# A change to a kernel

A Trainium2 kernel in raw Bass. Each change is traced through the code before it is run; then its result is given, and at the end why.

## The inputs

From the reference program:

~~~python
D_MODEL = 1024
BATCH = 1
SEQ = 256
DEPTH = 1
HEAD_DIM = 64
BRANCH_WIDTH = D_MODEL // 2
N_BRANCHES = 4
N_HEADS = BRANCH_WIDTH // HEAD_DIM
SSM_HEADS = N_HEADS
SSM_GROUPS = 2
SSM_STATE = 128
SSM_CONV = 4
SSM_CHUNK = 256
SSM_BC = SSM_GROUPS * SSM_STATE
SSM_CONV_DIM = BRANCH_WIDTH + 2 * SSM_BC
MOBA_BLOCK = 256
MOBA_TOPK = 3
MOBA_Q_CHUNK = 64
FOX_Q_BLOCK = 128
SWA_WINDOW = 128
SWA_KV_HEADS = 2
REL_BUCKETS = 32
REL_MAX_EXACT = REL_BUCKETS // 2
REL_MAX_DISTANCE = 1024
N_BIAS_HEADS = 2 * N_HEADS
D_FF = 256 * math.ceil(8 * D_MODEL / 3 / 256)
NORM_EPS = 1e-6
SPLIT_SIZES = (
    BRANCH_WIDTH,
    SSM_CONV_DIM,
    SSM_HEADS,
    3 * BRANCH_WIDTH,
    3 * BRANCH_WIDTH,
    N_HEADS,
    BRANCH_WIDTH,
    2 * SWA_KV_HEADS * HEAD_DIM,
    N_BRANCHES * D_MODEL,
)
D_IN_PROJ = sum(SPLIT_SIZES)
SPLIT_POINTS = [int(v) for v in np.cumsum(SPLIT_SIZES)[:-1]]
D_CONV = 1024
CONV_WIDTH = 31
RWKV_HEAD = 64
RWKV_HEADS = D_MODEL // RWKV_HEAD
def setup_inputs(seed=0):
    out = dict(first_inputs(seed))
    for name, value in second_inputs(seed + 1).items():
        if name != "x":
            out[name + "_2"] = value
    return out
def setup_inputs(seed=0):
    import zlib
    import numpy as np
    out = dict(_drawn_inputs(seed))
    spreads = {}
    factors = {'conv_b': 4.322,
     'sinks': 4.054,
     'ada_b_2': 8.0,
     'conv_b_2': 8.0,
     'conv_ln_g_2': 6.812,
     'conv_ln_b_2': 64.0,
     'rwkv_w2_2': 8.0,
     'rwkv_a0_2': 8.0,
     'rwkv_k_k_2': 18.558,
     'rwkv_k_a_2': 6.25,
     'rwkv_gn_g_2': 4.464,
     'rwkv_gn_b_2': 59.559}
    for name, (base, spread) in spreads.items():
        noise = np.random.default_rng([zlib.crc32(name.encode()), seed]).standard_normal(out[name].shape)
        drawn = base * np.exp(spread * noise) if base else spread * noise
        out[name] = jnp.asarray(drawn.astype(out[name].dtype))
    for name, factor in factors.items():
        out[name] = (out[name] * factor).astype(out[name].dtype)
    return out
~~~

## The kernel

This version passes the check below. Parts that the changes do not touch are left out, as marked.

~~~python
import math
from contextlib import ExitStack
import numpy as np
import concourse.bass as bass
from concourse import mybir
F32 = mybir.dt.float32
ACT = mybir.ActivationFunctionType
ALU = mybir.AluOpType
AX = mybir.AxisListType
T = 256
D = 1024
P = 128
# ... lines 13 to 15 left out
HD = 64
NH = W // HD
PAIRS = NH // 2
N_BR = 4
# ... lines 20 to 26 left out
R_PAIRS = D // P
CHUNK = 64
# ... lines 29 to 38 left out
def columns(*fields):
    at, out = 0, {}
# ... lines 41 to 50 left out
CCOL, NCCOL = columns(("ident", P), ("flip", P), ("upper", P), ("ones", P), ("upper2", P),
# ... lines 52 to 56 left out
NFIRST = CCOL["first"]
def shape_constants():
# ... lines 59 to 69 left out
    put("first", (i == t) | (i == t - 1) & (t % 2 == 1))
    for l in range(1, LEVELS):
        n = 1 << l
        at = CCOL["within"] + (l - 1) * CHUNK
        c[:, at:at + CHUNK] = (i == t) | (i // (2 * n) == t // (2 * n)) & (t // n % 2 == 0) & (i // n % 2 == 1)
# ... lines 75 to 85 left out
    gmask = np.zeros((2 * NH, 3 * P))
    gmask[:, dist < 0] = NEG
    gmask[NH:2 * NH, dist >= SWA_WINDOW] = NEG
    put("gmask", gmask)
# ... lines 90 to 97 stand in the diff
    def __init__(self, sem, by=1):
        self.sem, self.by, self.n, self.value = sem, by, 0, {}
    def step(self, name):
        self.n += self.by
        assert self.value.get(name, self.n) == self.n, name
        self.value[name] = self.n
        return self.sem, self.by
    def upto(self, name):
        return self.sem, self.value.get(name, 1)
# ... lines 107 to 112 left out
def build(nc, a, out):
    with ExitStack() as ctx:
# ... lines 115 to 120 left out
        in_slot = [tally(f"loads_into_slot{n}", 16) for n in range(N_SLOTS)]
# ... lines 122 to 134 left out
        bank = [ctx.enter_context(nc.psum_tensor(f"bank{n}", [P, 512], F32)) for n in range(8)]
        slots = sb("slots", P, N_SLOTS, D)
        slot = [slots[:, n, :] for n in range(N_SLOTS)]
        hT = sb("hT", P, KT, T)
# ... lines 139 to 148 left out
        th = sb("th", P, T)
# ... lines 150 to 156 left out
        def view3(ap, n):
            return ap.rearrange("p (a b) -> p a b", b=n)
# ... lines 159 to 167 left out
        def carve(*shape, rows=P):
            n = int(np.prod(shape))
            v = arena[0:rows, used[0]:used[0] + n]
            used[0] += n
            assert used[0] <= ARENA, used[0]
            if len(shape) == 2:
                v = v.rearrange("p (a b) -> p a b", a=shape[0])
            elif len(shape) == 3:
                v = v.rearrange("p (a b c) -> p a b c", a=shape[0], b=shape[1])
            return v
# ... lines 178 to 231 left out
        DOWN = FF_TILES // 2
        LATE = DOWN - 5
        BY_PRODUCT = DOWN - 3
# ... lines 235 to 252 left out
        def tokens(t):
            return slice(t * P, (t + 1) * P)
        def columns_half(h):
            return slice(h * 512, (h + 1) * 512)
# ... lines 257 to 267 left out
        def down_sums(j):
            s = 8 + 2 * (j % 2)
            first = slot[9 if j == DOWN - 1 else s]
            second = late_t[j - LATE] if j >= LATE else slot[s + 1]
            return first[:, 0:512], first[:, 512:], second[:, 0:512], second[:, 512:]
        omu = small[:, 56:81]
        used[0] = 0
        YR, CU, OG, GC, GR = (carve(KT, T) for _ in range(5))
# ... lines 276 to 281 left out
        low = carve(T)
# ... lines 283 to 296 left out
        Nt, Xs, Gs = (carve(CHUNKS, CHUNK) for _ in range(3))
        Zs, Mt, tokV = ([carve(CHUNKS, CHUNK) for _ in range(2)] for _ in range(3))
        RBK, tokBK = ([carve(2 * CHUNKS, CHUNK) for _ in range(2)] for _ in range(2))
        Fs, Sd = carve(HD), carve(HD)
# ... lines 301 to 306 stand in the diff
        bt = [slot[9 + n // 2][:, n % 2 * 512:(n % 2 + 1) * 512].rearrange("p (k n) -> p k n", n=P) for n in range(4)]
        bs = [slot[11][:, 0:512], slot[11][:, 512:], adaA[:, 2 * D:2 * D + 512]]
        def own_gates(j, n):
            at, far = 3 * KT * T + j * T + n * P, KT * T + (P if n == 0 else -P)
            return arena[:, at:at + 2 * far].rearrange("p (a b) -> p a b", a=2)[:, :, 0:P]
# ... lines 312 to 320 left out
        cv2 = hT
        ytok = hT[:, :, :].rearrange("p k n -> p (k n)").rearrange("p (t d) -> p t d", t=TT)
        NW = 17
        BQ, BK, BV, CV, CQ, CK, DQ, XS, ZS = range(9)
        SLICE = (0, 1, 2, 5, 3, 4, 6, 7, 8)
        S = {b + str(hh): (bank[n][:, 0:P], bank[n][:, P:3 * P]) for b, hh, n in (("b", 0, 2), ("b", 1, 6), ("c", 0, 3), ("c", 1, 7), ("d", 0, 4))}
# ... lines 327 to 331 left out
        NR = 9
        R_, K_, V_, VAL, GATE, OGP, ROG, GCP, GRP = range(NR)
        LNSUM, LNVAR = NR, NR + 1
        LAST = R_PAIRS - 1
        NEXT, OWN = (VAL, GATE, K_, R_, V_), (OGP, ROG, GCP, GRP)
        ORDER = [(w, 0) for w in NEXT]
# ... lines 338 to 340 left out
        PLACE = {wq: n for n, wq in enumerate(ORDER)}
        def proj(w, q):
            return half(PLACE[w, q] % 2)
# ... lines 344 to 347 left out
        def gate_sums(i, n):
            free = [gates[:, k:k + 2, :] for k in range(16, 8 * N_BR, 2) if k >= 8 * (i + 1)]
# ... lines 350 to 359 left out
        def cst2_of(name, n=CHUNK, off=0):
            at = CCOL[name] - NFIRST + off
# ... lines 362 to 370 left out
        def flat(tile):
            return tile.rearrange("p c n -> p (c n)")
# ... lines 373 to 400 left out
        def pe_pre(e):
# ... lines 402 to 416 left out
            for n in range(4):
                e.wait_ge(*in_slot[n].upto(f"pre.w{n}"))
                project(e, half(n), slot[n], hT).then_inc(*pe.step(f"bc{n}"))
            e.wait_ge(*in_slot[4].upto("pre.w4"))
            project(e, half(4), slot[4], hT).then_inc(*pe.step("dk"))
# ... lines 422 to 450 left out
        def weigh_two(e, i, one, two):
            def parts(what, hh):
# ... lines 453 to 457 left out
                at = "bc".index(what) * P + hh * HD
# ... lines 459 to 468 left out
        def pe_heads(e, i):
            def gate_pair(n):
                even, odd = GATE_SLOTS[n]
                one, two = gate_banks(i)
                s2, s3, s4 = gate_sums(i, n)
                low, high = hT[:, 0:4, :], hT[:, 4:8, :]
# ... lines 475 to 492 left out
            def qk_pair(b):
                even, odd = QK_SLOTS[b]
                one, two = qk_banks(i)
                s2, s3, s4 = gate_sums(i - 1, "bc".index(b))
                low, high = hT[:, 0:4, :], hT[:, 4:8, :]
# ... lines 498 to 702 left out
        def pe_gate_up(e, n):
            g, u = raw_slots(n)
            one, two = (view3(bank[2 * (n % 2) + b][:, :], P) for b in range(2))
            s1, s2, s3, s4 = weight_sums(n)
            t1, t2, t3, t4 = ht
            low, high = hT[:, 0:4, :], hT[:, 4:8, :]
# ... lines 709 to 713 left out
            quarter_product(e, bank[4 + n % 2][:, 0:P], slot[g][:, 0:512], low[:, :, tokens(0)]).then_inc(*pe.step(f"pa.{n}"))
# ... lines 715 to 717 left out
            quarter_product(e, one[:, 1, :], s2, t2).then_inc(*pe.step(f"p26.{n}"))
# ... lines 719 to 776 left out
        def pe_norm34(e):
# ... lines 778 to 798 left out
            e.wait_ge(*in_slot[VAL].upto("rw%d.0" % VAL))
            half_project(e, proj(VAL, 0), slot[VAL], 0)
            e.wait_ge(*in_slot[GATE].upto("rw%d.0" % GATE))
            half_project(e, proj(GATE, 0), slot[GATE], 0)
            turn_tokens_of(e, "norm4", 6, 1)
            low_rank_half(1).then_inc(*pe.step("lora"))
            half_project(e, proj(VAL, 0), slot[VAL], 1).then_inc(*pe.step(f"p{VAL}.0"))
            half_project(e, proj(GATE, 0), slot[GATE], 1).then_inc(*pe.step(f"p{GATE}.0"))
# ... lines 807 to 823 left out
                    end = e.matmul(out[r, c, :], chunks(src)[r, c, :], by[r, :], start=True, stop=True)
            return end
        def read_out(e, n):
            if n >= 0:
# ... lines 828 to 833 stand in the diff
                    name = {VAL: "hv", GATE: "cth", R_: "own.r", K_: "own.k", V_: "own.v", GCP: "gc", GRP: "gr"}[w]
                    e.wait_ge(*act.upto(f"{name}.{q}"))
        def projection(e, w, q):
            n = PLACE[w, q]
            e.wait_ge(*in_slot[w].upto(f"rw{w}.{q}"))
            read_out(e, n - 2)
            for k in range(KT):
                end = e.matmul(proj(w, q), slot[w][:, k * P:(k + 1) * P], hT[:, k, :], start=k == 0, stop=k == KT - 1)
                if k == KT - 1:
                    end.then_inc(*pe.step(f"p{w}.{q}"))
# ... lines 844 to 849 stand in the diff
            first, second = (slot[w] for w in (GCP, GRP))
            parts = ((one, 0, first[:, 0:512], low[:, :, tokens(0)]), (one, 1, first[:, 512:], high[:, :, tokens(0)]), (one, 2, bs[0], bt[1]),
                     (two, 0, second[:, 0:512], bt[0]), (two, 1, bs[1], bt[2]), (two, 2, bs[2], high[:, :, tokens(1)]), (two, 3, second[:, 512:], bt[3]))
            for n, (out, at, w, rhs) in enumerate(parts):
                if n == 0:
                    e.wait_ge(*in_slot[GCP].upto(f"rw{GCP}.{q}"))
                    read_out(e, PLACE[GCP, q] - 2)
                if n == 2:
                    e.wait_ge(*dve.upto("bt4"))
                    e.wait_ge(*dve.upto(f"bs4.{q}"))
                if n == 3:
                    read_out(e, PLACE[GRP, q] - 2)
                for k in range(4):
                    end = e.matmul(out[:, at, :], w[:, k * P:(k + 1) * P], rhs[:, k, :], start=k == 0, stop=k == 3)
                    if k == 3 and n in (2, 6):
                        end.then_inc(*pe.step(f"b126.{q}" if n == 2 else f"p{GRP}.{q}"))
                    if k % 2:
                        yield
        def layer_sum(e, w, src):
            if w == LNSUM:
                e.wait_ge(*dve.upto(f"taps.{LAST}"))
            else:
                e.wait_ge(*act.upto("ln.sq"))
            read_out(e, PLACE[w, LAST] - 2)
            for k in range(KT):
                end = e.matmul(proj(w, LAST), ones, src[:, k, :], start=k == 0, stop=k == KT - 1)
                if k == KT - 1:
                    end.then_inc(*pe.step("ln.sum" if w == LNSUM else "ln.var"))
                yield
        EARLY = {0: (9, 2), 1: (10, 3), 2: (11, 4), 3: (3, 0), 4: (4, 1)}
        def early_output(e, m):
            s, b = EARLY[m]
            e.wait_ge(*in_slot[s].upto(f"wr{m}"))
            if m == 0:
                e.wait_ge(*dve.upto(f"Z5.{LAST}"))
                e.wait_ge(*dve.upto(f"YR.{LAST - 2}"))
            if m == 1:
                e.wait_ge(*act.upto(f"X4.{LAST}"))
            if m == 2:
                e.wait_ge(*act.upto(f"tok.{LAST}"))
            if m == 3:
                e.wait_ge(*dve.upto("ln.ms"))
                e.wait_ge(*act.upto(f"gr.{LAST}"))
            for k in range(KT - 2):
                e.matmul(half(b), slot[s][:, k * P:(k + 1) * P], YR[:, k, :], start=k == 0, stop=False)
                yield
        def pe_first(e):
            for _ in projection(e, K_, 0):
# ... lines 898 to 901 left out
            low_rank_mm(e, 0).then_inc(*pe.step("low.0"))
            for _ in projection(e, R_, 0):
# ... lines 904 to 910 left out
            for _ in projection(e, V_, 0):
                pass
        def behind(e, j):
# ... lines 914 to 921 stand in the diff
                yield from projection(e, ROG, j)
                yield from layer_sum(e, LNSUM, CU)
                yield from projection(e, GCP, j)
            else:
                yield from layer_sum(e, LNVAR, lnq)
                yield from projection(e, GRP, LAST)
                for m in range(3):
                    yield from early_output(e, m)
        def pe_rwkv(e, j):
            p = j - 1
            levels, chain, more = j < R_PAIRS, j > 0, j < LAST
            steps = behind(e, j)
            gaps = FILL_FIRST if j == 0 else FILL if more else FILL_LAST if levels else FILL_END
# ... lines 935 to 1040 left out
            if more:
                low_rank_mm(e, j + 1).then_inc(*pe.step(f"low.{j + 1}"))
# ... lines 1043 to 1108 left out
        OUT_Z = (6, 7, 8, 1, 9, 10, 11, 3)
        def last_product(e, m, j, c=slice(0, 512)):
            even, odd = mT[:, 2 * j, :], mT[:, 2 * j + 1, :]
            first, second = OUT_Z[2 * j], OUT_Z[2 * j + 1]
# ... lines 1113 to 1141 left out
        CONV_BANKS = [view3(bank[b][:, :], P) for b in (6, 7)]
        def conv_rows(n):
            return mT[:, 2 * n:2 * n + 2, :].rearrange("p a (t b) -> p (a t) b", b=P)
        def conv_pair(e, n):
            (even, _), (odd, _) = OUT_C[2 * n], OUT_C[2 * n + 1]
            one, two = CONV_BANKS
            s2, s3, s4 = cs[n % 2]
            low, high = CU[:, 0:4, :], CU[:, 4:8, :]
# ... lines 1150 to 1322 left out
        def act_squares(e, tag, t, src, rows, at, order=(0, 1)):
# ... lines 1324 to 1362 left out
        def act_norm34(e):
# ... lines 1364 to 1368 left out
            def scaled(t):
                e.wait_ge(*pe.upto(f"norm4.turn{2 * t}"))
                for k in range(4):
                    e.activation(hT[:, k, tokens(t)], turned(4 + 2 * t, k), ACT.Identity, bias=mod[:, k:k + 1],
                                 scale=gsg[:, k:k + 1]).then_inc(*act.step(f"norm4.s{k}.{t}"))
# ... lines 1374 to 1386 left out
        def act_low_rank(e, j):
            e.wait_ge(*pe.upto(f"low.{j}"))
            if j:
                e.wait_ge(*dve.upto(f"R.{j - 1}"))
            e.activation(lw, bank[4][:, 0:T], ACT.Tanh, scale=0.5).then_inc(*act.step(f"lw.tanh.{j}"))
            e.activation(aT, bank[4][:, T:2 * T], ACT.Tanh, bias=a0h[:, j:j + 1], scale=0.5).then_inc(*act.step(f"a.tanh.{j}"))
        def act_decays(e, j):
            e.wait_ge(*pe.upto(f"cw.{j}"))
            if j == 0:
                e.wait_ge(*pool.upto("ex.first"))
            e.activation(en, bank[4][:, 0:T], ACT.Exp, bias=mid[:, 0:1], scale=-1.0).then_inc(*act.step(f"en.{j}"))
            e.activation(eI, chunks(bank[4][:, 0:T]), ACT.Exp, bias=mid[:, 1:2]).then_inc(*act.step(f"ex.{j}"))
            e.activation(eT[:, j * CHUNKS:(j + 1) * CHUNKS], bank[4][:, CHUNK - 1:T:CHUNK], ACT.Exp).then_inc(*act.step(f"eT.{j}"))
        def act_keys(e, j):
            e.wait_ge(*dve.upto(f"sh.k.{j}"))
            e.activation(rn, kT, ACT.Square, scale=PC("k_k", j)).then_inc(*act.step(f"kk.sq.{j}"))
# ... lines 1403 to 1405 left out
        def act_a(e, j):
# ... lines 1407 to 1409 left out
            e.activation(t1, aT, ACT.Identity, bias=oka[:, j:j + 1], scale=kah[:, j:j + 1]).then_inc(*act.step(f"t1.{j}"))
# ... lines 1411 to 1415 left out
        def act_pad(e, n, w, j):
# ... lines 1417 to 1421 left out
            e.activation(pads[n][:, 1:], proj(w, j), ACT.Copy).then_inc(*act.step(f"pad.{n}.{j}"))
            m = j + 8 * "rkv".index(n)
            e.activation(XW[n], proj(w, j), ACT.Copy, scale=omu[:, m:m + 1]).then_inc(*act.step(f"own.{n}.{j}"))
        def act_value(e, q):
# ... lines 1426 to 1428 left out
            e.activation(hv, proj(VAL, q), ACT.Copy, scale=0.5).then_inc(*act.step(f"hv.{q}"))
        def act_gate(e, q):
# ... lines 1431 to 1433 left out
            e.activation(cth, proj(GATE, q), ACT.Tanh, scale=0.5).then_inc(*act.step(f"cth.{q}"))
        def act_output(e, j):
# ... lines 1436 to 1438 left out
            e.activation(Oc, half(6), ACT.Copy).then_inc(*act.step(f"Oc.{j}"))
            e.activation(osq, half(6), ACT.Square, scale=HD ** -0.5).then_inc(*act.step(f"osq.{j}"))
# ... lines 1441 to 1451 left out
        def act_rwkv(e, j):
            p = j - 1
            levels, chain, more, last = j < R_PAIRS, j > 0, j < LAST, j == LAST
            def inverted(l):
                e.wait_ge(*dve.upto(f"Z{l}.{j}"))
                e.activation(all_columns_of(Xs, 0, 2 ** l), columns_of(half(3), 0, 2 ** l), ACT.Copy).then_inc(*act.step(f"X{l}.{j}"))
            def faded(c):
                e.wait_ge(*dve.upto(f"St{c}.{p}"))
                e.activation(Sd, St[:, c - 1, :], ACT.Copy, scale=eT[:, p * CHUNKS + c:p * CHUNKS + c + 1]).then_inc(*act.step(f"Sd{c}.{p}"))
            def half_gate(w, to, name, q):
                e.wait_ge(*pe.upto(f"p{w}.{q}"))
                e.activation(to, proj(w, q), ACT.Tanh, scale=0.5).then_inc(*act.step(f"{name}.{q}"))
            if j == 0:
                act_value(e, 1)
            if levels:
                e.wait_ge(*pe.upto(f"N.{j}"))
                e.activation(Nt, chunks(bank[2][:, 0:T]), ACT.Copy).then_inc(*act.step(f"N.{j}"))
                e.activation(tokV[j % 2], chunks(bank[2][:, T:]), ACT.Copy).then_inc(*act.step(f"tokV.{j}"))
            if j == 0:
                act_gate(e, 1)
            if levels and chain:
                for w, to in (("gc", GC[:, p, :]), ("gr", GR[:, p, :])):
                    e.wait_ge(*dve.upto(f"bq1221.{p}"))
                    e.activation(to, to, ACT.Tanh, scale=0.5).then_inc(*act.step(f"{w}.{p}"))
# ... lines 1476 to 1481 left out
            if more:
# ... lines 1483 to 1487 left out
            if last:
                half_gate(OGP, OG[:, j, :], "og.th", j)
# ... lines 1490 to 1495 left out
            if levels:
                inverted(2)
            if more:
# ... lines 1499 to 1501 left out
            if last:
                half_gate(ROG, rg[j % 3], "rg.th", j)
            if levels:
# ... lines 1505 to 1508 left out
            if more:
                act_kk(e, j + 1)
            if 1 < j < R_PAIRS:
                act_group_norm(e, j - 2)
# ... lines 1513 to 1526 stand in the diff
                e.wait_ge(*dve.upto("ln.c1"))
                e.activation(lnq[:, 4:8, :], CU[:, 4:8, :], ACT.Square).then_inc(*act.step("ln.sq"))
            if levels and chain:
                act_output(e, p)
            if levels:
                if more:
                    e.wait_ge(*pe.upto(f"b126.{j}"))
                    e.activation(GC[:, j, P:], gate_banks_of(j)[0][:, 0, :], ACT.Copy).then_inc(*act.step(f"bp1.{j}"))
                else:
                    half_gate(GCP, GC[:, j, :], "gc", j)
                if more:
                    pass
            else:
                half_gate(GRP, GR[:, LAST, :], "gr", LAST)
                for k in range(4):
                    e.wait_ge(*dve.upto(f"ln.b{k}"))
                    e.activation(cv2[:, k, :], CU[:, k, :], ACT.Tanh, scale=0.5).then_inc(*act.step(f"ln.th{k}"))
                act_output(e, p)
        def act_out(e):
            for k in range(4, KT):
                e.wait_ge(*dve.upto(f"ln.b{k}"))
                e.activation(cv2[:, k, :], CU[:, k, :], ACT.Tanh, scale=0.5).then_inc(*act.step(f"ln.th{k}"))
# ... lines 1549 to 1551 left out
            def deviation(t):
                e.wait_ge(*dve.upto(f"norm5.ms{t}"))
                e.activation(sums[:, 6 + t:7 + t], sums[:, 6 + t:7 + t], ACT.Sqrt, scale=1.0 / D).then_inc(*act.step(f"norm5.sd{t}"))
            for n in range(KT // 2):
                e.wait_ge(*pe.upto(f"c126.{n}"))
                e.activation(conv_rows(n)[:, 1, :], CONV_BANKS[0][:, 0, :], ACT.Copy).then_inc(*act.step(f"cp1.{n}"))
# ... lines 1558 to 1560 left out
            e.activation(uz, bank[DOWN_BANK[1]][:, :], ACT.Copy).then_inc(*act.step("uz"))
# ... lines 1562 to 1570 left out
            e.activation(ytok[:, 1, 512:], ytok[:, 1, 512:], ACT.Copy, scale=sums[:, 9:10]).then_inc(*act.step("y1.1"))
# ... lines 1572 to 1582 left out
        def dve_norm1(e):
# ... lines 1584 to 1596 left out
            for k in range(0, KT, 2):
                e.wait_ge(*pe.upto(f"norm1.turn{k}"))
                e.tensor_scalar(hT[:, k, :], half(k % 4), PC("norm_mix", k), None, ALU.mult).then_inc(*dve.step(f"norm1.h{k}"))
# ... lines 1600 to 1610 left out
        def dve_pre(e):
# ... lines 1612 to 1625 left out
            e.tensor_tensor(v, ps_small, row[:, 0:2 * NH].unsqueeze(1).to_broadcast([P, TT, 2 * NH]), ALU.add).then_inc(*dve.step("sp.v0"))
# ... lines 1627 to 1662 left out
        def dve_heads(e, i):
# ... lines 1664 to 1684 left out
            def weights(hh):
# ... lines 1686 to 1689 left out
                for n, b in enumerate("bcd"):
                    for t in range(TT):
                        at, m = (0, P) if t == 0 else (P + 1, T)
# ... lines 1693 to 1716 left out
            def slice_sums(n):
                even, odd = GATE_SLOTS[n]
                s2, s3, s4 = gate_sums(i, n)
                a11, a12, a21, a22 = (slot[s][:, columns_half(h)] for s in (even, odd) for h in range(2))
# ... lines 1721 to 1748 left out
            def qk_sums(b, i):
                even, odd = QK_SLOTS[b]
                s2, s3, s4 = gate_sums(i - 1, "bc".index(b))
                a11, a12, a21, a22 = (slot[s][:, columns_half(h)] for s in (even, odd) for h in range(2))
# ... lines 1753 to 1976 left out
        def dve_first_sums(e, n):
            q, one = ffq[n % 2], view3(bank[2 * (n % 2)][:, :], P)
# ... lines 1979 to 2071 left out
        def dve_norm34(e):
            dve_block1_rows(e, 0)
            for t in range(TT):
# ... lines 2075 to 2080 left out
                first, last = (2 * t + h for h in order)
# ... lines 2082 to 2116 left out
            e.tensor_tensor(low, padz[:, 0:T], padz[:, 1:], ALU.subtract).then_inc(*dve.step("lora.d"))
# ... lines 2118 to 2122 left out
            e.tensor_copy(AL[HD:P, :], low[HD:P, :]).then_inc(*dve.step("AL"))
# ... lines 2124 to 2184 left out
        def group_norm(e, g):
# ... lines 2186 to 2190 left out
            e.tensor_tensor(YR[:, g, :], Oc, rg[g % 3], ALU.mult).then_inc(*dve.step(f"YR.{g}"))
        def dve_first(e):
# ... lines 2193 to 2208 left out
            quarter_sums(e, bt, "bt", (act.upto("norm4.s3.1"), dve.upto("norm4.s7.1"), pe.upto("lora")))
        def dve_rwkv(e, j):
            p, g = j - 1, j - 2
            levels, chain, more, last, end = j < R_PAIRS, j > 0, j < LAST, j == LAST, j == R_PAIRS
# ... lines 2213 to 2229 left out
            def turned(l):
                if l:
                    e.wait_ge(*pe.upto(f"XZ{l}.{j}"))
                    e.transpose(flat(Zs[j % 2]), half(3)).then_inc(*dve.step(f"Z{l}.{j}"))
                else:
                    e.wait_ge(*pool.upto(f"Z0.{j}"))
                    e.transpose(flat(Xs), flat(Zs[j % 2])).then_inc(*dve.step(f"X0.{j}"))
            def inverted(l):
                e.wait_ge(*pe.upto(f"XZ{l}.{j}"))
# ... lines 2239 to 2248 stand in the diff
                    e.wait_ge(*in_slot[GCP].upto(f"rw{GCP}.{j}"))
                    e.wait_ge(*in_slot[GRP].upto(f"rw{GRP}.{j}"))
                    e.tensor_tensor(bs[1], a11, a21, ALU.subtract).then_inc(*dve.step(f"bs3.{j}"))
                elif k == 1:
                    e.wait_ge(*dve.upto(f"bs3.{j}"))
                    e.tensor_tensor(a21, a21, a22, ALU.add).then_inc(*dve.step(f"bs1.{j}"))
                elif k == 2:
                    e.wait_ge(*dve.upto(f"bs1.{j}"))
                    e.tensor_tensor(bs[0], a21, a11, ALU.subtract).then_inc(*dve.step(f"bs2.{j}"))
                else:
                    e.wait_ge(*dve.upto(f"bs2.{j}"))
                    e.tensor_tensor(bs[2], a12, bs[0], ALU.subtract).then_inc(*dve.step(f"bs4.{j}"))
            def first_quarter(q):
                e.wait_ge(*act.upto(f"bp1.{q}"))
                e.tensor_tensor(own_gates(q, 0), GC[:, q, P:].unsqueeze(1).to_broadcast([P, 2, P]), gate_banks_of(q)[0][:, 1:3, :],
                                ALU.add).then_inc(*dve.step(f"bq11.{q}"))
            def other_quarters(q):
                two = gate_banks_of(q)[1]
                e.wait_ge(*pe.upto(f"p{GRP}.{q}"))
                e.wait_ge(*dve.upto(f"bq11.{q}"))
                e.tensor_tensor(own_gates(q, 1), GR[:, q, P:].unsqueeze(1).to_broadcast([P, 2, P]), two[:, 0:2, :],
# ... lines 2270 to 2276 left out
            if levels and chain:
# ... lines 2278 to 2284 left out
            if levels:
                e.wait_ge(*pe.upto(f"bonus.{j}"))
                e.tensor_tensor(bonus[j % 3], vT, half(5), ALU.mult).then_inc(*dve.step(f"bonus.{j}"))
                taps(e, j, *((14, 16) if not j else (18, 21) if more else (18, 20)))
                turned(0)
                taps(e, j, *((16, 18) if not j else (21, 27) if more else (20, 22)))
# ... lines 2291 to 2294 left out
            if levels:
# ... lines 2296 to 2299 left out
                taps(e, j, 18, 23)
            if levels:
                e.wait_ge(*pe.upto(f"M.{j}"))
# ... lines 2303 to 2310 stand in the diff
                join_taps(e, j)
                conv_input(e, j + 1)
                taps(e, j + 1, 0, 4)
            if end:
# ... lines 2315 to 2319 left out
            if levels:
                grown(2)
            if chain:
                state(2)
# ... lines 2324 to 2333 stand in the diff
                conv_input(e, j + 1)
                taps(e, j + 1, 0, 2)
            elif more:
                taps(e, j + 1, 4, 10)
            if more:
                operand_k(e, j + 1)
            if last:
                taps(e, j, 27, CONV2)
                join_taps(e, j)
                og_silu()
            if end:
                e.wait_ge(*pe.upto("ln.var"))
                e.tensor_scalar(rsc, proj(LNVAR, LAST), 1.0 / D, 1e-5, ALU.mult, ALU.add).then_inc(*dve.step("ln.ms"))
# ... lines 2347 to 2349 left out
            if levels:
# ... lines 2351 to 2356 left out
            if levels:
                e.wait_ge(*pe.upto(f"RBK.{j}"))
                e.tensor_tensor(RBK[j % 2], chunks(bank[5][:, :]), each(cst2_of("up"), 2 * CHUNKS), ALU.mult).then_inc(*dve.step(f"RBK.{j}"))
                turned(3)
            if more:
                shift(e, "r", j + 1)
# ... lines 2363 to 2368 stand in the diff
                e.wait_ge(*dve.upto("ln.rs"))
                layer_scale(e, 0, 4)
                layer_shift(e, 0, 2)
            if chain:
                state(3)
            if levels:
                grown(4)
            if chain:
                forced(3)
# ... lines 2378 to 2385 stand in the diff
                if not chain:
                    taps(e, j + 1, 6, 10)
            if 1 < j < R_PAIRS:
                group_norm_scale(e, g)
            if last:
                e.wait_ge(*pe.upto("ln.sum"))
                e.tensor_scalar(t1, proj(LNSUM, LAST), 1.0 / D, None, ALU.mult).then_inc(*dve.step("ln.mean"))
            if end:
                layer_shift(e, 2, 4)
                layer_scale(e, 4, 7)
            if chain:
                solved(3)
            if levels:
# ... lines 2399 to 2405 stand in the diff
                e.tensor_tensor(CU[:, 4:8, :], CU[:, 4:8, :], t1.unsqueeze(1).to_broadcast([P, 4, T]), ALU.subtract).then_inc(*dve.step("ln.c1"))
# ... lines 2407 to 2412 stand in the diff
            if end:
                layer_scale(e, 7, 8)
                layer_shift(e, 4, 8)
# ... lines 2416 to 2419 left out
        def conv_slice_sum(e, n, k):
            (even, _), (odd, _) = OUT_C[2 * n], OUT_C[2 * n + 1]
            s2, s3, s4 = cs[n % 2]
            a11, a12, a21, a22 = (slot[s][:, columns_half(h)] for s in (even, odd) for h in range(2))
            if k == 0:
# ... lines 2425 to 2428 left out
                e.tensor_tensor(s3, a11, a21, ALU.subtract).then_inc(*dve.step(f"cs3.{n}"))
            elif k == 1:
                e.wait_ge(*dve.upto(f"cs3.{n}"))
                e.tensor_tensor(a21, a21, a22, ALU.add).then_inc(*dve.step(f"cs1.{n}"))
            elif k == 2:
                e.wait_ge(*dve.upto(f"cs1.{n}"))
                e.tensor_tensor(s2, a21, a11, ALU.subtract).then_inc(*dve.step(f"cs2.{n}"))
            else:
                e.wait_ge(*dve.upto(f"cs2.{n}"))
                e.tensor_tensor(s4, a12, s2, ALU.subtract).then_inc(*dve.step(f"cs4.{n}"))
# ... lines 2439 to 2447 left out
        def layer_gate(e, lo, hi):
            for k in range(lo, hi):
                e.wait_ge(*act.upto(f"ln.th{k}"))
                e.scalar_tensor_tensor(out=CU[:, k, :], in0=cv2[:, k, :], scalar=1.0, in1=CU[:, k, :], op0=ALU.add, op1=ALU.mult).then_inc(*dve.step(f"ln.si{k}"))
            for k in range(lo, hi):
                e.wait_ge(*dve.upto(f"ln.si{k}"))
                e.tensor_tensor(CU[:, k, :], CU[:, k, :], OG[:, k, :], ALU.mult).then_inc(*dve.step(f"ln.y{k}"))
        def dve_out(e):
            def conv_out(n):
# ... lines 2457 to 2459 left out
                e.tensor_tensor(q[:, 1:3, :], q[:, 3:4, :].to_broadcast([P, 2, P]), two[:, 0:2, :], ALU.add).then_inc(*dve.step(f"cu43.{n}"))
# ... lines 2461 to 2660 left out
            e.tensor_tensor(Zs[j % 2], Nt, each(cst2_of("first")), ALU.mult).then_inc(*pool.step(f"Z0.{j}"))
# ... lines 2662 to 2664 left out
        def pool_last(e):
            for j in range(KT // 2):
                s, even, odd = mz[j], mT[:, 2 * j, :], mT[:, 2 * j + 1, :]
                first, second = OUT_Z[2 * j], OUT_Z[2 * j + 1]
# ... lines 2669 to 2675 left out
            for j in range(KT // 2):
                first, second = OUT_Z[2 * j], OUT_Z[2 * j + 1]
# ... lines 2678 to 2698 left out
        def load(e, n, src, name, rows=P, width=D):
            to = slot[n][0:rows, 0:width]
# ... lines 2701 to 2716 left out
        def sp_heads(e, i):
# ... lines 2718 to 2730 left out
            def head_load(n, i):
                last = {BQ: "qb", BK: "kb", CQ: "qc", CK: "kc", DQ: "g5734.1", BV: "vbc", CV: "vbc", XS: "g5734.3", ZS: "g5734.3"}
                first = {BQ: "bc0", BK: "bc1", BV: "bc2", CV: "bc3", CQ: "dk"}
# ... lines 2734 to 2737 left out
                elif n in first:
                    e.wait_ge(*pe.upto(first[n]))
# ... lines 2740 to 2742 left out
                for hh, r in enumerate(HEAD_ROWS):
                    src = a["w_heads"][(i // 2 + 2 * hh) * NW + SLICE[DQ], :, :]
                    e.dma_start(view3(slot[DQ], P)[:, :, r], view3(src, P)[:, :, HEAD_ROWS[i % 2]]).then_inc(
# ... lines 2746 to 2749 left out
            more = i < PAIRS - 1
# ... lines 2751 to 2794 left out
        def sp_mix(e):
            free = {0: f"q5734.b.{PAIRS - 1}", 1: f"q5734.b.{PAIRS - 1}", 2: f"vbc.{PAIRS - 1}", 3: f"vbc.{PAIRS - 1}"}
            for m in range(KT):
                for b in BRANCHES:
                    e.wait_ge(*pe.upto(f"br{b}.{m - 1}" if m else free[b]))
# ... lines 2800 to 2804 left out
        def sp_block2_constants(e, n):
            if n == 4:
                e.dma_start(grow, a["g_final"].to_broadcast([P, D])).then_inc(*in_g.step("g"))
# ... lines 2808 to 2823 left out
        def sp_ffn(e):
            free = (f"br0.{KT - 1}", f"br1.{KT - 1}", f"br2.{KT - 1}", f"br3.{KT - 1}")
            for n in range(FF_TILES):
                for h, what in enumerate("gu"):
# ... lines 2828 to 2832 left out
                    else:
                        e.wait_ge(*pe.upto(free[s] if n < PLAIN else f"u{n - 4}" if n < 4 + PLAIN else f"p5734.{n - 4}"))
                    load(e, s, a["w_gu"][2 * n + h, :, :], f"w{what}{n}")
                sp_block2_constants(e, n)
            for j in range(DOWN):
                e.wait_ge(*pe.upto(f"p5734.{FF_TILES - 4 + j}" if j < 4 else f"down{3 if j == DOWN - 1 else j - 4}"))
                for h, (to, loads) in enumerate(down_rows(j)):
                    e.dma_start(to, a["w_down"][(2 * j + h) * P:(2 * j + h + 1) * P, :]).then_inc(*loads.step(f"wd{2 * j + h}"))
                if j == DOWN - 2:
                    e.wait_ge(*pe.upto(f"down{LATE - 1}"))
                    load(e, N_SLOTS - 1, a["w_lora"], "wlora")
        def sp_rwkv(e):
            free = {R_: f"down{LATE}", K_: f"down{LATE}", VAL: f"down{BY_PRODUCT - 1}", V_: f"down{BY_PRODUCT - 1}",
                    GATE: "down.p1", ROG: "down.p1", GRP: "down.p5", OGP: "down.p3", GCP: "down.p3"}
            summed = {R_: LATE, K_: LATE, VAL: BY_PRODUCT - 1, V_: BY_PRODUCT - 1, GATE: BY_PRODUCT, ROG: DOWN - 2,
                      OGP: BY_PRODUCT, GCP: DOWN - 2}
            def load_projection(w, j):
                e.wait_ge(*pe.upto(f"p{GRP if w == GCP else w}.{j - 1}" if j else free[w]))
                if j == 0 and w in summed:
                    e.wait_ge(*dve.upto(f"wt3.{summed[w]}"))
                    e.wait_ge(*dve.upto(f"wt4.{summed[w]}"))
                load(e, w, a["w_rwkv"][j * NR + w, :, :], f"rw{w}.{j}")
            for w in (R_, K_, VAL, V_, GATE, ROG, GRP, OGP, GCP):
                load_projection(w, 0)
            for w in NEXT:
                load_projection(w, 1)
            for j in range(1, R_PAIRS):
                if j < LAST:
# ... lines 2861 to 2864 left out
        def sp_out(e):
# ... lines 2866 to 2869 left out
            e.wait_ge(*pe.upto(f"p{GRP}.{LAST - 1}"))
            for m in range(3):
                load_rwkv(m, EARLY[m][0])
            e.wait_ge(*pe.upto(f"p{VAL}.{LAST}"))
            load_rwkv(3, EARLY[3][0])
            e.wait_ge(*pe.upto(f"p{GATE}.{LAST}"))
            load_rwkv(4, EARLY[4][0])
            for m, before in enumerate((K_, R_, V_, OGP, ROG, GCP, GRP)):
                e.wait_ge(*pe.upto(f"p{before}.{LAST}"))
# ... lines 2879 to 2884 left out
            for k, before in enumerate(("c5734.2", "c5734.2", "c5734.3", "c5734.3", "r0", "r1", "r2", "r3")):
                e.wait_ge(*pe.upto(before))
                load(e, OUT_Z[k], a["w_out2"][:, :, k * P:(k + 1) * P].rearrange("n p c -> p n c"), f"wz{k}")
            for name, by in (("y0.0", dve), ("y0.1", dve), ("y1.1", act), ("y1.0", dve)):
                t, h = int(name[1]), int(name[3])
                e.wait_ge(*by.upto(name))
                e.dma_start(out[t * P:(t + 1) * P, columns_half(h)], ytok[:, t, columns_half(h)]).then_inc(*to_out.step(name))
# ... lines 2892 to 2989 left out
~~~

## The check

Each version is built for the chip and then run in the instruction-level simulator with its race detector on. The run must end, and the outputs must be finite and agree with the reference within bounds. A version can fail by a data race, a semaphore race, a deadlock, NaN or inf, wrong values, a read of memory that it has not written, or a refusal by the build. The simulator fills memory that was never written with NaN and refuses most reads of bytes that still belong to an earlier tile.

## Change 1, to the kernel above

~~~diff
--- before.py
+++ after.py
@@ -90,8 +90,8 @@
     put("cmask", np.where(r + q > P - 1, -NEG, 0.0))
     put("mid", np.tile(np.array([[-MID, MID, 64e-5]]), (P, 1)))
     return c
-FILL = (0, 12, 11, 12, 11, 13, 13)
-FILL_FIRST = (14, 9, 9, 10, 10, 10, 10)
+FILL = (0, 11, 11, 11, 11, 12, 12)
+FILL_FIRST = (13, 9, 9, 9, 9, 9, 10)
 FILL_LAST = (0, 6, 5, 5, 5, 5, 6)
 FILL_END = (0, 3, 3, 2, 3, 3, 3, 3, 3, 3, 3, 3, 2)
 class Tally:
@@ -301,6 +301,8 @@
         Us, St = carve(CHUNKS, HD), carve(CHUNKS - 1, HD)
         bonus, rg = ([carve(T) for _ in range(3)] for _ in range(2))
         Oc, osq, grs, hv, cth = (carve(T) for _ in range(5))
+        oraw = carve(4, P)
+        osum = [carve(512) for _ in range(3)]
         rT, kT, vT = (XW[n] for n in "rkv")
         eE, eI = ex[:, :, 0:CHUNK], ex[:, :, 1:]
         mid = cst[:, CCOL["mid"]:CCOL["mid"] + 3]
@@ -828,6 +830,8 @@
                 w, q = ORDER[n]
                 if w in (GCP, GRP) and q < LAST:
                     e.wait_ge(*dve.upto(f"bq11.{q}" if w == GCP else f"bq1221.{q}"))
+                elif w in (OGP, ROG) and q < LAST:
+                    e.wait_ge(*dve.upto(f"oq11.{q}" if w == OGP else f"oq1221.{q}"))
                 elif w in (OGP, ROG, LNSUM, LNVAR):
                     e.wait_ge(*dve.upto({OGP: f"og.{q}", ROG: f"rg.{q}", LNSUM: "ln.mean", LNVAR: "ln.ms"}[w]))
                 else:
@@ -844,6 +848,29 @@
                 yield
         def gate_banks_of(q):
             return [view3(bank[PLACE[w, q] % 2][:, :], P) for w in (GCP, GRP)]
+        def output_banks_of(q):
+            return [view3(bank[PLACE[w, q] % 2][:, :], P) for w in (OGP, ROG)]
+        def own_output_pair(e, q):
+            one, two = output_banks_of(q)
+            low, high = hT[:, 0:4, :], hT[:, 4:8, :]
+            first, second = (slot[w] for w in (OGP, ROG))
+            parts = ((one, 0, first[:, 0:512], low[:, :, tokens(0)]), (one, 1, first[:, 512:], high[:, :, tokens(0)]), (one, 2, osum[0], bt[1]),
+                     (two, 0, second[:, 0:512], bt[0]), (two, 1, osum[1], bt[2]), (two, 2, osum[2], high[:, :, tokens(1)]), (two, 3, second[:, 512:], bt[3]))
+            for n, (out, at, w, rhs) in enumerate(parts):
+                if n == 0:
+                    e.wait_ge(*in_slot[OGP].upto(f"rw{OGP}.{q}"))
+                    read_out(e, PLACE[OGP, q] - 2)
+                if n == 2:
+                    e.wait_ge(*dve.upto("bt4"))
+                    e.wait_ge(*dve.upto(f"os4.{q}"))
+                if n == 3:
+                    read_out(e, PLACE[ROG, q] - 2)
+                for k in range(4):
+                    end = e.matmul(out[:, at, :], w[:, k * P:(k + 1) * P], rhs[:, k, :], start=k == 0, stop=k == 3)
+                    if k == 3 and n in (2, 6):
+                        end.then_inc(*pe.step(f"o126.{q}" if n == 2 else f"p{ROG}.{q}"))
+                    if k % 2:
+                        yield
         def own_gate_pair(e, q):
             one, two = gate_banks_of(q)
             low, high = hT[:, 0:4, :], hT[:, 4:8, :]
@@ -914,8 +941,7 @@
             if j < LAST:
                 for w in NEXT:
                     yield from projection(e, w, j + 1)
-                for w in (OGP, ROG):
-                    yield from projection(e, w, j)
+                yield from own_output_pair(e, j)
                 yield from own_gate_pair(e, j)
             elif j == LAST:
                 yield from projection(e, OGP, j)
@@ -1513,14 +1539,16 @@
             if more:
                 if j:
                     act_pad(e, "v", V_, j + 1)
-                half_gate(OGP, OG[:, j, :], "og.th", j)
+                e.wait_ge(*pe.upto(f"o126.{j}"))
+                e.activation(oraw[:, 1, :], output_banks_of(j)[0][:, 0, :], ACT.Copy).then_inc(*act.step(f"op1.{j}"))
             if levels:
                 inverted(4)
-            if more:
-                half_gate(ROG, rg[j % 3], "rg.th", j)
-            if levels:
                 e.wait_ge(*pe.upto(f"tok.{j}"))
                 e.activation(tokBK[j % 2], chunks(bank[4][:, :]), ACT.Copy).then_inc(*act.step(f"tok.{j}"))
+            if more:
+                for n, (to, name) in enumerate(((OG[:, j, :], "og.th"), (rg[j % 3], "rg.th"))):
+                    e.wait_ge(*dve.upto(f"oq1221.{j}"))
+                    e.activation(to, flat(oraw[:, 2 * n:2 * n + 2, :]), ACT.Tanh, scale=0.5).then_inc(*act.step(f"{name}.{j}"))
             if last:
                 e.wait_ge(*pool.upto("ln.c0"))
                 e.activation(lnq[:, 0:4, :], CU[:, 0:4, :], ACT.Square).then_inc(*act.step("ln.sq0"))
@@ -2239,10 +2267,40 @@
                 e.tensor_copy(all_columns_of(Zs[j % 2], 1, 2 ** l), joined(2, 2 ** l)).then_inc(*dve.step(f"Z{l}.{j}"))
             def og_silu():
                 e.wait_ge(*act.upto(f"og.th.{j}"))
-                e.scalar_tensor_tensor(out=OG[:, j, :], in0=OG[:, j, :], scalar=1.0, in1=proj(OGP, j), op0=ALU.add, op1=ALU.mult).then_inc(*dve.step(f"og.{j}"))
+                raw = flat(oraw[:, 0:2, :]) if more else proj(OGP, j)
+                e.scalar_tensor_tensor(out=OG[:, j, :], in0=OG[:, j, :], scalar=1.0, in1=raw, op0=ALU.add, op1=ALU.mult).then_inc(*dve.step(f"og.{j}"))
             def rg_silu():
                 e.wait_ge(*act.upto(f"rg.th.{j}"))
-                e.scalar_tensor_tensor(out=rg[j % 3], in0=rg[j % 3], scalar=1.0, in1=proj(ROG, j), op0=ALU.add, op1=ALU.mult).then_inc(*dve.step(f"rg.{j}"))
+                raw = flat(oraw[:, 2:4, :]) if more else proj(ROG, j)
+                e.scalar_tensor_tensor(out=rg[j % 3], in0=rg[j % 3], scalar=1.0, in1=raw, op0=ALU.add, op1=ALU.mult).then_inc(*dve.step(f"rg.{j}"))
+            def output_sum(k):
+                a11, a12, a21, a22 = (slot[s][:, columns_half(h)] for s in (OGP, ROG) for h in range(2))
+                if k == 0:
+                    e.wait_ge(*in_slot[OGP].upto(f"rw{OGP}.{j}"))
+                    e.wait_ge(*in_slot[ROG].upto(f"rw{ROG}.{j}"))
+                    e.tensor_tensor(osum[1], a11, a21, ALU.subtract).then_inc(*dve.step(f"os3.{j}"))
+                elif k == 1:
+                    e.wait_ge(*dve.upto(f"os3.{j}"))
+                    e.tensor_tensor(a21, a21, a22, ALU.add).then_inc(*dve.step(f"os1.{j}"))
+                elif k == 2:
+                    e.wait_ge(*dve.upto(f"os1.{j}"))
+                    e.tensor_tensor(osum[0], a21, a11, ALU.subtract).then_inc(*dve.step(f"os2.{j}"))
+                else:
+                    e.wait_ge(*dve.upto(f"os2.{j}"))
+                    e.tensor_tensor(osum[2], a12, osum[0], ALU.subtract).then_inc(*dve.step(f"os4.{j}"))
+            def first_output_sums():
+                e.wait_ge(*act.upto(f"op1.{j}"))
+                e.tensor_tensor(oraw[:, 0:4:3, :], oraw[:, 1:2, :].to_broadcast([P, 2, P]), output_banks_of(j)[0][:, 1:3, :],
+                                ALU.add).then_inc(*dve.step(f"oq11.{j}"))
+            def other_output_sums():
+                two = output_banks_of(j)[1]
+                e.wait_ge(*pe.upto(f"p{ROG}.{j}"))
+                e.wait_ge(*dve.upto(f"oq11.{j}"))
+                e.tensor_tensor(oraw[:, 1:3, :], oraw[:, 3:4, :].to_broadcast([P, 2, P]), two[:, 0:2, :], ALU.add).then_inc(*dve.step(f"ou43.{j}"))
+                e.wait_ge(*dve.upto(f"ou43.{j}"))
+                e.tensor_tensor(oraw[:, 3, :], oraw[:, 2, :], two[:, 0, :], ALU.add).then_inc(*dve.step(f"oq22.{j}"))
+                e.wait_ge(*dve.upto(f"oq22.{j}"))
+                e.tensor_tensor(oraw[:, 1:3, :], oraw[:, 1:3, :], two[:, 2:4, :], ALU.add).then_inc(*dve.step(f"oq1221.{j}"))
             def slice_sum(k):
                 a11, a12, a21, a22 = (slot[s][:, columns_half(h)] for s in (GCP, GRP) for h in range(2))
                 if k == 0:
@@ -2303,8 +2361,9 @@
                 e.tensor_tensor(Mt[j % 2], chunks(bank[6][:, T:]), each(cst2_of("st")), ALU.mult).then_inc(*dve.step(f"M.{j}"))
                 turned(1)
             if more:
-                slice_sum(0)
+                output_sum(0)
                 dve_decays(e, j + 1)
+                output_sum(1)
             if levels:
                 taps(e, j, *((23, 28) if not j else (27, CONV2) if more else (22, 27)))
             if j and more:
@@ -2324,10 +2383,10 @@
             if levels:
                 turned(2)
             if more:
-                slice_sum(1)
-                slice_sum(2)
+                output_sum(2)
                 shift(e, "k", j + 1)
                 operand_kp(e, j + 1)
+                output_sum(3)
             if j == 0:
                 taps(e, j, 28, CONV2)
                 join_taps(e, j)
@@ -2363,6 +2422,8 @@
                 bonus_keys(e, j + 1)
                 taps(e, j + 1, *((10, 13) if j else (2, 6)))
                 kk_lengths(e, j + 1)
+                slice_sum(0)
+                slice_sum(1)
             if last:
                 rg_silu()
             if end:
@@ -2378,8 +2439,9 @@
             if levels:
                 turned(4)
             if more:
+                first_output_sums()
+                slice_sum(2)
                 slice_sum(3)
-                og_silu()
                 operand_b(e, j + 1)
                 shift(e, "v", j + 1)
                 operand_a(e, j + 1)
@@ -2399,7 +2461,7 @@
                 grown(5)
                 inverted(5)
             if more:
-                rg_silu()
+                other_output_sums()
                 operand_r(e, j + 1)
             if last:
                 e.wait_ge(*dve.upto("ln.mean"))
@@ -2407,6 +2469,8 @@
             if 1 < j < R_PAIRS:
                 group_norm(e, g)
             if more:
+                og_silu()
+                rg_silu()
                 taps(e, j + 1, 13 if chain else 10, 18)
             if more:
                 first_quarter(j)
~~~

### Trace

1. The diff in order.
   - `FILL`, `FILL_FIRST`: the filler steps taken per PE gap.
   - Carves: `oraw` (4×128) and three `osum` (512 each) in `arena`.
   - `read_out`: for `q < LAST`, waits `oq11`/`oq1221` instead of `og`/`rg`.
   - PE `output_banks_of`, `own_output_pair`: seven quarter products from `slot[OGP]`, `slot[ROG]`, `osum`, `bt` into two PSUM banks. They signal `o126.q` and `p{ROG}.q`.
   - `behind`: for `j < LAST`, the two projections OGP and ROG are replaced by the pair.
   - ACT: copies one product into `oraw` (`op1`); the tanh now reads `oraw` after `oq1221`.
   - DVE: `og_silu`/`rg_silu` read `oraw`; `output_sum`, `first_output_sums`, `other_output_sums` are new.
   - DVE `dve_rwkv`: `output_sum` 0..3 take the old `slice_sum` places, the slice sums move later, and the silus move after the output sums.

2. Fill counts. `projection` yields once per `k`, so eight per call. Before: 7 × 8 = 56, plus 14 for the gate pair (7 parts × 2), giving 70, against `FILL` total 72. After: 5 × 8 + 14 + 14 = 68. New `FILL` is 11+11+11+11+12+12 = 68, and `FILL_FIRST` is 13+9×5+10 = 68. Every step is drawn.

3. Space. The carves add 512 + 1536 = 2048 F32, or 8 KiB per partition, inside `arena` under `assert used[0] <= ARENA`. `ARENA` and several carves are in lines left out, so the total cannot be formed; no finding rests on it.

4. Could PE and DVE wait on each other around `os4`? For a middle j the running totals of `FILL` are 11, 22, 33, 44, 55, 68. NEXT takes steps 1 to 40, and output parts 0 and 1 take 41 to 44. Part 2, which waits `os4.{j}`, begins at step 45, the first of a new gap. DVE gives `output_sum(3)` after `turned(2)`, before its `RBK` and `turned(3)` waits. The gap positions are in lines left out; the printed part shows no cycle.

5. Do the gates reach `read_out` before their release? Output steps are 41 to 54, so GCP starts at 55 and waits `oq11`, which DVE issues after `turned(4)`. Part 3 of the gates waits `oq1221`, which follows `inverted(5)`. Previously GRP part 3 waited `rg` at the same DVE place, in the last gap as well. ACT's `op1` waits `o126.{j}`, reached at step 50, inside the gap of steps 45 to 55; the old `og.th` waited for step 48 in the gap 47 to 59. No new cycle is visible.

6. Operands of the new arithmetic. `oq11` writes `oraw` quarters 0 and 3 from quarter 1 (SBUF) and PSUM quarters 1:3. `ou43` writes quarters 1, 2 from quarter 3 and PSUM. Then `oq22` and `oq1221` follow, each behind a DVE wait. One PSUM input per instruction is legal by the Trainium skill's PSUM page. Algebra: quarter 0 = p1+p2; quarter 3 = p1+p6; u4 = quarter 3+p5, which with p3 or p4 gives a cross quarter, and with p7 gives quarter 3. The form matches `other_quarters` as far as printed.

7. Reuse of `osum` and `oraw` across j. `output_sum(0)` of j+1 is behind DVE's own wait `pe.upto(f"p{ROG}.{j}")` in `other_output_sums`, so PE has finished reading `osum`. ACT's `op1.{j+1}` waits `o126.{j+1}`, whose matmul waited `os4.{j+1}`, itself after `rg_silu` of j on the strict-FIFO DVE queue. These two close.

8. Who now signals the names that were removed? `projection(e, OGP, j)` carried `end.then_inc(*pe.step(f"p{w}.{q}"))`, so it stepped `p{OGP}.{j}`. The pair steps `f"o126.{q}" if n == 2 else f"p{ROG}.{q}"`, at n = 2 and n = 6. For q = 0..6 nothing printed steps `p{OGP}.q`; only q = 7 keeps it, by `yield from projection(e, OGP, j)` in the `j == LAST` branch. Does a reader of that name remain?

9. `load_projection`, untouched, has `e.wait_ge(*pe.upto(f"p{GRP if w == GCP else w}.{j - 1}" if j else free[w]))`. GCP is renamed to GRP, because of the names `p{GCP}` and `p{GRP}` the gate pair signals only `p{GRP}`. OGP has no such renaming. For w = OGP, j = 1 the name is `p{OGP}.0`, with no value. `upto` returns `self.value.get(name, 1)`, so the wait becomes PE semaphore ≥ 1. That was met long before: PE passed `bc0` in the pre stage. The wait holds nothing.

10. Does some other wait hold the OGP reload back? The loop for j ≥ 1 has lines left out, but OGP reloads must pass through this queue, as `own_output_pair` waits `rw{OGP}.{q}` for each q. The waits for NEXT loads name `p{w}` of NEXT projections, which run in `behind` before the output pair of the same j. Even after `p{V_}.1` (from `behind(0)`), SP may issue OGP 1 while output pair 0 is still ahead: parts 0 and 1 read `first[:, 0:512]` and `first[:, 512:]` of `slot[OGP]`, and DVE `output_sum` reads `a11`, `a12` there. An OWN wait such as `p{ROG}.0` could guard OGP only if its load were issued first; the listed initial order places ROG before OGP, but OWN itself is `(OGP, ROG, GCP, GRP)`. The exact loop is unseen.

11. Could the data wait order it instead? `rw{OGP}.0` orders load 0 before the reads; it says nothing about the next write. After `load(e, w, ...)` issues, the DMA runs independently. So write of `slot[OGP]` for j+1 and the PE and DVE reads for j are unordered. The bytes are the same 128 × 1024 tile.

12. Weighing. The reload of `slot[OGP]` lost its only named guard on seven trips, since `p{OGP}.q` is no longer produced and the default of 1 lets it through. A race detector would meet this before any output is compared, though stale or future weights would also give wrong values. The arena total and the gap placement remain unseen but show no fault. The forecast is a data race between the SP load of OGP and its readers on PE and DVE.

Verdict before the run: it fails with a data race (chance of passing: 6 in 100).

### Result

The version failed with a data race.

~~~text
RaceCondition: Single-core race (core 0)
WRITE(slots) without proper synchronization with prior op READ(slots) which is DVE instruction #958, but this WRITE is only synchronized with DVE instructions through #956. The current op is SDMA packets on HWDGE queue of SP (qSPDynamicHW) engines 0,1,2,3,4,5,6,7,8,9,10,11,12,13,14,15 (#254 on engine 0).
Prior Instruction I-9064 : DVE TensorTensor wait:S[steps_done_by_dve]>=897 out=[dt.float32@arena_set+29032:[[30800, 128], [1, 512]]] in=[dt.float32@slots_set+6144:[[12288, 128], [1, 512]], dt.float32@slots_set+5120:[[12288, 128], [1, 512]]] op=AluOpType.subtract  update:S[steps_done_by_dve]++1
Current Instruction I-11572 :  SP DMACopy wait:S[steps_done_by_pe]>=1 out=[dt.float32@slots_set+5120:[[12288, 128], [1, 1024]]] in=[dt.float32@in_w_rwkv_set+1835008:[[1024, 128], [1, 1024]]] queue=qSPDynamicHW mode=Copy oob_is_err=True cce_op=AluOpType.bypass single_packet=False ant_dge_precooked=True  update:S[loads_into_slot5]+=16
~~~

## Trying a fix

Step 9 found this fault. The SP load waits only for `steps_done_by_pe` >= 1, the default of `p{OGP}.0`, and writes slot 5, which DVE #958 reads. The load must wait for `p{ROG}`, signalled after the pair's last matmul.

~~~diff
--- before.py
+++ after.py
@@ -2912,5 +2912,5 @@
                       OGP: BY_PRODUCT, GCP: DOWN - 2}
             def load_projection(w, j):
-                e.wait_ge(*pe.upto(f"p{GRP if w == GCP else w}.{j - 1}" if j else free[w]))
+                e.wait_ge(*pe.upto(f"p{ {GCP: GRP, OGP: ROG}.get(w, w) }.{j - 1}" if j else free[w]))
                 if j == 0 and w in summed:
                     e.wait_ge(*dve.upto(f"wt3.{summed[w]}"))
~~~

`p{ROG}.q` follows every matmul of the pair, and the pair waited for `os4.q`, which follows the DVE reads of both slots. One wait therefore covers the PE and DVE readers. The previous pair needs none of the loads held back, so a deadlock is unlikely. The loop for later j is partly left out, and a second race behind this early one remains the main risk. Chance of passing: 84 in 100.

The patched version passed the check.

The pass confirms the new guard under the check; the patched version was not run on a chip. The patch cures the fault and keeps the whole change. "The load must wait for `p{ROG}`" is too strong: `o126.{j - 1}` also follows every read of `slot[OGP]`, since part 2 comes after parts 0 and 1 and waits for `os4`, and it comes four products earlier.

## Why change 1 failed

In this kernel a load may overwrite a slot only when the waits that SP has passed, one or several together, order it after every earlier read of the bytes it writes. Before the change, `projection(e, OGP, j)` stepped `p{OGP}.{j}`, and that held the reload back.

A chip is exposed too: no wait holds the DMA back until these reads are done, and the Trainium skill's architecture page calls unsynchronised access to the same memory a real hazard. Not run on a chip.

The trace in hindsight. Steps 8 and 9 decided it, and they hold.

False:
- Step 1, "`output_sum` 0..3 take the old `slice_sum` places": 0 and 2 do. `output_sum(1)` comes after `dve_decays`, `output_sum(3)` after `operand_kp`.
- Step 4, "11, 22, 33, 44, 55, 68": the fifth total is 56.
- Step 5, "reached at step 50": part 2 covers steps 45 and 46, so `o126` comes at 46; the "gap of steps 45 to 55" is 45 to 56.
- Step 6, "with p3 or p4 gives a cross quarter": one sum does not serve both. Quarter 1 adds `two[0]` and `two[2]`, quarter 2 `two[1]` and `two[3]`.

Steps 3, 4 and 10 rest partly on left-out lines. The race settles step 10; the patched version's pass settles space and gaps for the check.

To carry over. When a change replaces a call that signals a named step, look for every wait on the old name, above all where an unknown name falls back to a value that is already met, as in `self.value.get(name, 1)`.
